# A change to a kernel

A Trainium2 kernel in raw Bass. Each change is traced through the code before it is run; then its result is given, and at the end why.

## The inputs

From the reference program:

~~~python
D_MODEL = 4096
BATCH = 1
SEQ = 256
DEPTH = 1
CHUNK = 64
Q_BLOCK = 128
HEAD_DIM = 128
ATTN_WIDTH = D_MODEL // 2
ATTN_HEADS = ATTN_WIDTH // HEAD_DIM
RNN_WIDTH = D_MODEL // 2
RNN_BLOCKS = 16
RNN_BLOCK_DIM = RNN_WIDTH // RNN_BLOCKS
CONV_W = 4
RG_C = 8.0
N_BRANCH = 2
EPS = 1e-6
IN_SPLITS = (ATTN_WIDTH, ATTN_WIDTH, ATTN_WIDTH, ATTN_WIDTH, ATTN_HEADS, RNN_WIDTH, RNN_WIDTH)
IN_COLS = sum(IN_SPLITS)
kernel_name = "hybrid_fox_rglru_gated_merge"
_drawn_inputs = setup_inputs
def setup_inputs(seed: int = 0) -> dict:
    key = jax.random.key(seed)
    ks = jax.random.split(key, 24)
    D = D_MODEL
    f32 = jnp.float32
    nrm = lambda k, shape, s: jax.random.normal(k, shape, f32) * s
    x = nrm(ks[0], (BATCH, SEQ, D), 1.0)
    c = nrm(ks[1], (BATCH, D), 1.0)
    w_ada = nrm(ks[2], (D, 3 * D), 0.5 * D ** -0.5)
    b_ada = nrm(ks[3], (3 * D,), 0.02)
    norm_w = 1.0 + nrm(ks[4], (D,), 0.02)
    w_in = nrm(ks[5], (D, IN_COLS), D ** -0.5)
    b_f = 3.0 + nrm(ks[6], (ATTN_HEADS,), 0.5)
    q_norm_w = 1.0 + nrm(ks[7], (HEAD_DIM,), 0.02)
    k_norm_w = 1.0 + nrm(ks[8], (HEAD_DIM,), 0.02)
    conv_w = nrm(ks[9], (CONV_W, RNN_WIDTH), CONV_W ** -0.5)
    conv_b = nrm(ks[10], (RNN_WIDTH,), 0.02)
    w_rg_a = nrm(ks[11], (RNN_BLOCKS, RNN_BLOCK_DIM, RNN_BLOCK_DIM), RNN_BLOCK_DIM ** -0.5)
    b_rg_a = nrm(ks[12], (RNN_WIDTH,), 0.02)
    w_rg_x = nrm(ks[13], (RNN_BLOCKS, RNN_BLOCK_DIM, RNN_BLOCK_DIM), RNN_BLOCK_DIM ** -0.5)
    b_rg_x = nrm(ks[14], (RNN_WIDTH,), 0.02)
    a_base = jax.random.uniform(ks[15], (RNN_WIDTH,), f32, 0.9, 0.999)
    sig_l = a_base ** (1.0 / RG_C)
    lru_lambda = jnp.log(sig_l) - jnp.log1p(-sig_l)
    w_br_attn = nrm(ks[16], (ATTN_WIDTH, D), ATTN_WIDTH ** -0.5)
    w_br_rnn = nrm(ks[17], (RNN_WIDTH, D), RNN_WIDTH ** -0.5)
    w_gate = nrm(ks[18], (D, N_BRANCH * D), D ** -0.5)
    b_gate = nrm(ks[19], (N_BRANCH * D,), 0.02)
    w_out = nrm(ks[20], (D, D), D ** -0.5)
    return {"x": x, "c": c, "w_ada": w_ada, "b_ada": b_ada, "norm_w": norm_w,
            "w_in": w_in, "b_f": b_f, "q_norm_w": q_norm_w, "k_norm_w": k_norm_w,
            "conv_w": conv_w, "conv_b": conv_b, "w_rg_a": w_rg_a, "b_rg_a": b_rg_a,
            "w_rg_x": w_rg_x, "b_rg_x": b_rg_x, "lru_lambda": lru_lambda,
            "w_br_attn": w_br_attn, "w_br_rnn": w_br_rnn, "w_gate": w_gate,
            "b_gate": b_gate, "w_out": w_out}
def setup_inputs(seed=0):
    import zlib
    import numpy as np
    out = dict(_drawn_inputs(seed))
    spreads = {}
    factors = {'b_ada': 3.884,
     'norm_w': 8.0,
     'b_f': 6.715,
     'q_norm_w': 8.0,
     'k_norm_w': 8.0,
     'conv_b': 6.569,
     'w_rg_a': 2.871,
     'b_rg_a': 64.0,
     'b_rg_x': 41.322,
     'b_gate': 21.846}
    for name, (base, spread) in spreads.items():
        noise = np.random.default_rng([zlib.crc32(name.encode()), seed]).standard_normal(out[name].shape)
        drawn = base * np.exp(spread * noise) if base else spread * noise
        out[name] = __import__('jax').numpy.asarray(drawn.astype(out[name].dtype))
    for name, factor in factors.items():
        out[name] = (out[name] * factor).astype(out[name].dtype)
    return out
~~~

## The kernel

This version passes the check below. Parts that the changes do not touch are left out, as marked.

~~~python
from contextlib import ExitStack
import concourse.bass as bass
from concourse import mybir
F32 = mybir.dt.float32
F32R = mybir.dt.float32r
ALU = mybir.AluOpType
ACT = mybir.ActivationFunctionType
AX = mybir.AxisListType
P = 128
D = 4096
SEQ = 256
NT = SEQ // P
KT = D // P
HEADS = 16
WIDTH = HEADS * P
BLOCKS = WIDTH // P
TAPS = 4
EPS = 1e-6
CW = 512
UK = 2
BPJ = CW // P
LAND = 4
PARTS = 2
ACCS = 2
CH = D // CW
GU = D // (UK * P)
RU = WIDTH // (UK * P)
XR_COL = 4 * WIDTH + HEADS
K_BLK, V_BLK, ZA_BLK, XR_BLK, ZR_BLK = 16, 32, 48, 64, 80
GROUPS = 8
ADA_T = D // P
KPG = KT // GROUPS
FIRST_SLOTS = 16
FIRST_ACC = 3
FIRST_BY_PE = (9, 17)
WARM = 28
RING = 3
ADA_NUM, ADA_DEN = 4, 5
READY = 8
LOG1P_TERMS = 7
RES_TILES = ADA_T
RES_SLOTS = 4
def ada_slot(i):
    return i * ADA_DEN // ADA_NUM
def ada_done(a):
    return a + 1 - sum(1 for p in FIRST_BY_PE if p <= a) + (a >= ADA_T - 1)
def ada_use(i):
    return max(min(i + 1, 3), ada_slot(i) - 1)
def group_last(g):
    return ada_use(g * ADA_T - 1)
def wave_plan(main=16, aux=8, least=3):
# ... lines 52 to 68 left out
PLAN = wave_plan()
ENDING = [j for j, _, k1 in PLAN if k1 == GU]
KINDS = [("za", ZA_BLK, 3 * WIDTH), ("q", 0, 0), ("k", K_BLK, WIDTH), ("v", V_BLK, 2 * WIDTH),
         ("zr", ZR_BLK, XR_COL + WIDTH), ("xr", XR_BLK, XR_COL)]
COLUMNS = {}
# ... lines 74 to 76 left out
JOBS = []
UNITS = []
def add_job(kind, index, units, k0):
    JOBS.append((kind, index, len(UNITS), units, k0))
    for i in range(units):
        UNITS.append((len(JOBS) - 1, k0 + i))
for job, k0, k1 in PLAN:
    add_job("w", (job, k0 == 0, k1 == GU), k1 - k0, k0)
N_A = len(UNITS)
# ... lines 86 to 88 left out
N_R = len(UNITS)
# ... lines 90 to 92 left out
N_O = len(UNITS)
for cc in range(CH):
    add_job("out", cc, GU, 0)
N_ALL = len(UNITS)
N_W_JOBS = len(PLAN)
def last_unit(j):
    return JOBS[j][2] + JOBS[j][3] - 1
FREED = []
# ... lines 101 to 108 left out
FINAL = {}
# ... lines 110 to 112 left out
def is_silu(j):
    kind, index, *_ = JOBS[j]
    return kind == "w" and index[2] and COLUMNS[index[0]][0] in ("za", "zr")
EMPTY_AT, SILU_AT = {}, {}
# ... lines 117 to 121 left out
N_F = group_last(GROUPS - 1) + READY + 1
# ... lines 123 to 131 left out
N_RQK = stat_u + 1
N_HEAD = max(N_RQK + 4, last_unit(FINAL["v", 3]) + 3)
HEAD_STEPS = ("turn", "score", "probs", "value", "y")
PE_ORDER = ("score", "value", "y", "probs", "turn")
ACT_ORDER = ("turn", "probs", "score", "y")
DVE_ORDER = ("score", "probs", "value", "y")
HEADS_AT = {}
# ... lines 139 to 141 left out
N_HEADS_END = max(HEADS_AT)
FROW_AT = {}
# ... lines 144 to 146 left out
RG_EVERY = 10
RSUM_AT = [N_R + (q + 1) * 2 * (GU + RU) for q in range(CH // 2)]
RG_START = [N_HEADS_END + 3 + RG_EVERY * n for n in range(BLOCKS)]
assert RG_START[-1] + RG_EVERY + 10 <= N_R + 5
MT_AT = {N_O - RU + 1 + 2 * k: k for k in range(CH)}
RES_AT = {}
# ... lines 153 to 155 left out
class Steps:
    def __init__(self, eng, sem):
        self.eng, self.sem, self.n = eng, sem, 0
        self.last = None
    def did(self, instruction, sem=None, value=None):
        if sem is None:
            self.n += 1
            instruction.then_inc(self.sem, 1)
            self.last = (self.sem, self.n)
        else:
            instruction.then_inc(sem, 1)
            self.last = (sem, value)
    def sync(self):
        if self.last is not None:
            self.eng.wait_ge(*self.last)
def build(nc, x, c, w_ada, b_ada, norm_w, w_in, b_f, q_norm_w, k_norm_w, conv_w, conv_b,
# ... lines 172 to 174 left out
    with ctx:
        top = [(nc.sbuf_base + 31) // 32 * 32]
        def region(nbytes):
            at = top[0]
            top[0] += (nbytes + 31) // 32 * 32
            assert top[0] <= nc.sbuf_usable_end
            return at
        def at(name, shape, dt, offset):
            return nc.alloc_sbuf_tensor_at(name, shape, dt, offset=offset)
        def psum(name, shape):
            return ctx.enter_context(nc.psum_tensor(name, shape, F32))
        def sem(name):
            return ctx.enter_context(nc.semaphore(name))
        K = 1024
        r_hi, r_lo = region(32 * K), region(32 * K)
        r_store = region(96 * K)
        r_land, r_whi, r_wlo = region(16 * K), region(8 * K), region(8 * K)
        r_scr = region(12 * K)
        h_hi = at("h_hi", [P, KT, NT, P], F32R, r_hi)
        h_lo = at("h_lo", [P, KT, NT, P], F32R, r_lo)
        acc = at("acc", [P, GROUPS, 2, CW], F32, r_hi)
        x_sq = at("x_sq", [P, D], F32, r_hi + 16 * K)
        xt = at("xt", [P, KT, NT, P], F32, r_lo)
        store = at("store", [P, 96, NT, P], F32, r_store)
        blk = lambda b: r_store + b * K
        x_full = at("x_full", [P, NT, D], F32, blk(0))
        ada_first = at("ada_first", [P, FIRST_SLOTS, 2, CW], F32, blk(32))
        ya_hi = at("ya_hi", [P, HEADS, NT, P], F32R, blk(0))
# ... lines 203 to 209 left out
        land = at("land", [P, LAND, UK, CW], F32, r_land)
        w_hi = at("w_hi", [P, PARTS, UK, CW], F32R, r_whi)
        w_lo = at("w_lo", [P, PARTS, UK, CW], F32R, r_wlo)
        raw1 = at("raw1", [P, P], F32, r_wlo)
        raw2 = at("raw2", [P, P], F32, r_wlo + 512)
        ident = at("ident", [P, P], F32, region(512))
        ones = at("ones", [P, P], F32, region(512))
        r_mask = region(512)
        mask = at("mask", [P, P], F32, r_mask)
        ones_r = at("ones_r", [P, P], F32R, r_mask)
        cols = at("cols", [P, P], F32, region(512))
        prm = at("prm", [P, P], F32, region(512))
        cvec = at("cvec", [P, ADA_T], F32, region(128))
        csig = at("csig", [P, ADA_T], F32, region(128))
        sp = at("sp", [P, 2, BLOCKS], F32, region(128))
        spt = at("spt", [P, 6, BLOCKS], F32, region(384))
        modc = at("modc", [P, 2, KPG], F32, region(32))
        rstd = at("rstd", [P, NT], F32, region(32))
        bf_col = at("bf_col", [16, 1], F32, region(32))
        f_col = at("f_col", [P, NT, HEADS], F32, region(128))
        mx = at("mx", [P, NT], F32, region(32))
        den = at("den", [P, 2, NT], F32, region(32))
        rden = at("rden", [P, 2, NT], F32, region(32))
        rqk = at("rqk", [P, 2 * HEADS, NT], F32, region(256))
        ada_ring = at("ada_ring", [P, RING, 2, CW], F32, r_scr)
        wf = at("wf", [P, KT, HEADS], F32, r_scr)
        wf_parts = at("wf_parts", [P, KT, 3, HEADS], F32R, r_scr + 2 * K)
        f_more = at("f_more", [HEADS, SEQ], F32, r_scr + 9 * K)
        lt = at("lt", [HEADS, 6, SEQ], F32, r_scr)
        ff = at("ff", [HEADS, SEQ], F32, r_scr + 6 * K)
        junk = at("junk", [P, P], F32, r_scr + 4 * K)
        qn = at("qn", [P, 2, NT, P], F32, r_scr)
# ... lines 242 to 261 left out
        ps_c = psum("ps_c", [P, 512])
        ps_d = psum("ps_d", [P, 512])
# ... lines 264 to 273 left out
        first_columns = lambda s, kk: (ps_c, ps_d)[kk // 2][:, (s * 2 + kk % 2) * P:(s * 2 + kk % 2 + 1) * P]
# ... lines 275 to 280 left out
        ada_used, ada_by_pe, dve_step = sem("ada_used"), sem("ada_by_pe"), sem("dve_step")
        c_in, small_in, bf_in = sem("c_in"), sem("small_in"), sem("bf_in")
        x_in = [sem(f"x_in{t}") for t in range(NT)]
        silu_c = sem("silu_c")
        consts, cols_t, cols_rdy = sem("consts"), sem("cols_t"), sem("cols_rdy")
        c_sig, ss_rdy, ms_rdy, rt_rdy, rstd_rdy = (sem("c_sig"), sem("ss_rdy"), sem("ms_rdy"),
                                                   sem("rt_rdy"), sem("rstd_rdy"))
        xs_rdy, xt_t, xt_rdy = sem("xs_rdy"), sem("xt_t"), sem("xt_rdy")
        colsum, mod_rdy, h_rnd, h_rdy = sem("colsum"), sem("mod_rdy"), sem("h_rnd"), sem("h_rdy")
        first_modc, first_mod = sem("first_modc"), sem("first_mod")
        sp_in, sp_e = sem("sp_in"), sem("sp_e")
        wf_in, wf_hi, wf_rdy, f_done, f_shift = (sem("wf_in"), sem("wf_hi"), sem("wf_rdy"),
                                                      sem("f_done"), sem("f_shift"))
        lf_in, lf_e, f_sum, f_kept = sem("lf_in"), sem("lf_e"), sem("f_sum"), sem("f_kept")
        f_zero, f_turned, f_cols, f_row_in, masked = (sem("f_zero"), sem("f_turned"), sem("f_cols"),
                                                      [sem(f"f_row_in{i}") for i in range(2)], sem("masked"))
# ... lines 297 to 310 left out
        res_used, racc_h, racc_rdy, ones_rdy = (sem("res_used"), sem("racc_h"), sem("racc_rdy"),
                                                sem("ones_rdy"))
# ... lines 313 to 318 left out
        rows = lambda w: w.rearrange("(k p) n -> p k n", p=P)
# ... lines 320 to 324 left out
        def weights(n):
            j, k = UNITS[n]
            kind, index = JOBS[j][:2]
            src, col = {"w": (w_in_v, 0), "ga": (w_gate_v, 0), "gr": (w_gate_v, D), "ba": (w_ba_v, 0),
                        "br": (w_br_v, 0), "out": (w_out_v, 0)}[kind]
            col += COLUMNS[index[0]][3] if kind == "w" else index * CW
            return src[:, k * UK:(k + 1) * UK, col:col + CW]
        mt_ps = ps_t[:].rearrange("p a b c d -> p (a b) c d")
        f_dram = nc.dram_tensor("f_dram", (HEADS, SEQ), F32).ap()
# ... lines 334 to 360 left out
            def load(n):
                if n >= LAND:
                    sp_.wait_ge(split_done, n - LAND + 1)
                sp_.dma_start(land[:, n % LAND], weights(n)).then_inc(landed[n % LAND], 16)
# ... lines 365 to 456 left out
        def _(act):
            def hi(n):
                act.wait_ge(landed[n % LAND], n // LAND * 16 + 16)
                if n >= PARTS:
                    act.wait_ge(hi_used, n - PARTS + 1)
                    act.wait_ge(split_done, n - PARTS + 1)
                act.activation(w_hi[:, n % PARTS], land[:, n % LAND], ACT.Copy).then_inc(hi_rdy, 1)
            def scale_x(i):
                for t in range(NT):
                    part = x_full[:, t, i * 1024:(i + 1) * 1024]
                    act.activation(part, part, ACT.Copy, scale=rstd[:, t:t + 1]).then_inc(xs_rdy, 1)
            def take_xt(i):
                act.wait_ge(xt_t, i + 1)
                act.activation(xt[:, 2 * i:2 * i + 2], turned_bank(i), ACT.Copy).then_inc(xt_rdy, 1)
            def round_h(g):
                act.wait_ge(mod_rdy, g)
                part = slice(g * KPG, (g + 1) * KPG)
                act.activation(h_hi[:, part], xt[:, part], ACT.Copy).then_inc(h_rnd, 1)
            def round_first(k):
                act.activation(h_hi[:, k].rearrange("p t d -> p (t d)"), xt[:, k].rearrange("p t d -> p (t d)"),
                               ACT.Identity, bias=modc[:, 0, k:k + 1], scale=modc[:, 1, k:k + 1]).then_inc(h_rnd, 1)
            def mod_first(k):
                part = xt[:, k].rearrange("p t d -> p (t d)")
                act.activation(part, part, ACT.Identity, bias=modc[:, 0, k:k + 1], scale=modc[:, 1, k:k + 1]
                               ).then_inc(first_mod, 1)
# ... lines 482 to 488 left out
            act.dma_start(raw2[0:64, :], conv_w.rearrange("t (a b) -> (t a) b", b=P)).then_inc(small_in, 16)
            act.dma_start(raw2[64:80, :], one(conv_b)).then_inc(small_in, 16)
            act.dma_start(raw2[80:96, :], one(b_rg_a)).then_inc(small_in, 16)
            act.dma_start(raw2[96:112, :], one(b_rg_x)).then_inc(small_in, 16)
            act.dma_start(raw2[112:128, :], one(lru_lambda)).then_inc(small_in, 16)
            act.dma_start(bf_col[:], b_f.rearrange("(a b) -> a b", b=1)).then_inc(bf_in, 16)
            for t in range(NT):
                act.wait_ge(x_in[t], 16)
                if t:
                    act.wait_ge(ss_rdy, t)
                act.activation(x_sq[:], x_full[:, t], ACT.Square, accum_out=mx[:, t:t + 1]).then_inc(ss_rdy, 1)
            act.wait_ge(ms_rdy, 1)
            act.activation(mx[:], mx[:], ACT.Sqrt).then_inc(rt_rdy, 1)
# ... lines 502 to 519 left out
            def head_step(step, h):
                if step == "turn":
# ... lines 522 to 524 left out
                    act.activation(qkt[:, 0], tq[:, 0:2].rearrange("p a b -> p (a b)"), ACT.Copy,
                                   scale=cols[:, 98:99]).then_inc(qkt_rdy, 1)
                    act.activation(qkt[:, 1], tq[:, 2:4].rearrange("p a b -> p (a b)"), ACT.Copy
                                   ).then_inc(qkt_rdy, 1)
# ... lines 529 to 546 left out
            def rg_step(off, n):
                if off == 6:
# ... lines 549 to 551 left out
                    act.activation(xc[:], rt[n % 2][:, 0:2].rearrange("p a b -> p (a b)"), ACT.Identity,
                                   bias=prm[:, 64 + n:65 + n], scale=prm[:, 48 + n:49 + n]).then_inc(tap0, 1)
                if off == RG_EVERY + 2:
                    act.wait_ge(rg_done, n + 1)
# ... lines 556 to 559 left out
                    act.wait_ge(ri_rdy, n * 4 + 1)
                    act.activation(th[:], ri[:, 0], ACT.Tanh, scale=sp[:, 0, n:n + 1]).then_inc(ri_rdy, 1)
                if off == RG_EVERY + 3:
                    act.activation(av[:], ri[:, 0], ACT.Exp, scale=sp[:, 1, n:n + 1]).then_inc(ri_rdy, 1)
                if off == RG_EVERY + 5:
                    act.wait_ge(m2_rdy, n + 1)
                    act.activation(bx[:], bx[:], ACT.Sqrt, scale=2.0).then_inc(mult_rdy, 1)
                if off == RG_EVERY + 7:
                    act.wait_ge(hh_rdy, n + 1)
                    act.activation(yr_hi[:, n].rearrange("p t d -> p (t d)"), hh[:], ACT.Copy).then_inc(yr_h, 1)
            def mt_round(k):
                act.wait_ge(mt_t, k + 1)
                act.activation(h_hi[:, k * BPJ:(k + 1) * BPJ], mt_ps, ACT.Copy).then_inc(mt_h, 1)
            n_stat = n_silu = 0
            for n in range(PARTS, N_ALL):
# ... lines 575 to 577 left out
                    act.wait_ge(unit_done, n - PARTS + 1)
                    b0 = COLUMNS[JOBS[j][1][0]][2]
                    act.activation(store[:, b0:b0 + BPJ].rearrange("p b t d -> p t b d"),
                                   ps_acc[:, j % ACCS].rearrange("p t (b d) -> p t b d", d=P), ACT.Copy
                                   ).then_inc(acc_copied, 1)
                for g in range(1, GROUPS):
                    if n == group_last(g) + 5:
                        round_h(g)
                if n == N_F + 2:
                    act.wait_ge(wf_in, 16)
                    act.activation(wf_parts[:, :, 0], wf[:], ACT.Copy).then_inc(wf_hi, 1)
                if n == N_F + 7:
                    act.wait_ge(f_done, 1)
                    act.activation(f_more[:], bank4[2 * HEADS:3 * HEADS, 0:SEQ], ACT.Copy).then_inc(f_shift, 1)
                if n == N_F + 8:
                    act.wait_ge(lf_in, 1)
                    act.activation(lt[:, 1], lt[:, 0], ACT.Exp, scale=-1.0).then_inc(lf_e, 1)
                    act.wait_ge(sp_in, 1)
                    act.activation(spt[:, 1], spt[:, 0], ACT.Exp, scale=-1.0).then_inc(sp_e, 1)
                for jq, b, t in STATS_AT.get(n, []):
                    act.wait_ge(acc_free, FREED[jq][1])
# ... lines 599 to 621 left out
                    rg_step(n - RG_START[b], b)
                if N_A <= n < N_O + 3:
                    g, u = divmod(n - N_A, GU + RU)
                    if u == GU + 2:
                        act.wait_ge(acc_free, FREED[N_W_JOBS + 2 * g][1])
                        act.activation(gate[:], gate[:], ACT.Sigmoid).then_inc(gate_rdy, 1)
                if n == N_R:
                    act.activation(ones_r[:], ones[:], ACT.Copy).then_inc(ones_rdy, 1)
                if n + 2 in RSUM_AT:
                    q = RSUM_AT.index(n + 2)
                    act.wait_ge(res_used, (q + 1) * RES_TILES)
                    if q:
                        act.wait_ge(rsum, q)
                    act.activation(racc_hi[:], racc[:], ACT.Copy).then_inc(racc_h, 1)
                if n - 2 in MT_AT:
                    mt_round(MT_AT[n - 2])
        @block.vector
        def _(dve):
            st = Steps(dve, dve_step)
            def lo(n):
                dve.wait_ge(hi_rdy, n + 1)
                if n >= PARTS:
                    dve.wait_ge(unit_done, n - PARTS + 1)
                dve.tensor_tensor(w_lo[:, n % PARTS], land[:, n % LAND], w_hi[:, n % PARTS].bitcast(F32),
                                  ALU.subtract).then_inc(split_done, 1)
            def ada(a):
                g, t = divmod(a, ADA_T)
                flat = acc[:, g or FIRST_ACC].rearrange("p s n -> p (s n)")
                if g == 0:
                    dve.wait_ge(ada_first_in[t % FIRST_SLOTS], t // FIRST_SLOTS * 16 + 16)
                    src = ada_first[:, t % FIRST_SLOTS].rearrange("p s n -> p (s n)")
                else:
                    b = a - ADA_T
                    dve.wait_ge(ada_in[b % RING], b // RING * 16 + 16)
                    src = ada_ring[:, b % RING].rearrange("p s n -> p (s n)")
                if a == ADA_T - 1:
                    dve.wait_ge(ada_used, ada_done(a) - 2)
                    for part in (slice(0, CW // 2), slice(CW // 2, CW)):
                        sums = acc[:, FIRST_ACC, :, part]
                        dve.scalar_tensor_tensor(sums, ada_first[:, t % FIRST_SLOTS, :, part], cvec[:, t:t + 1], sums,
                                                 ALU.mult, ALU.add).then_inc(ada_used, 1)
                    return
                if t == 0:
                    ins = dve.tensor_scalar(flat, src, cvec[:, 0:1], None, ALU.mult)
                else:
                    dve.wait_ge(ada_used, ada_done(a) - 1)
                    ins = dve.scalar_tensor_tensor(flat, src, cvec[:, t:t + 1], flat, ALU.mult, ALU.add)
                ins.then_inc(ada_used, 1)
            def mod_columns(k0, k1, bank, sums, *signal):
                if k0 < KPG:
                    found = bank[:].rearrange("p (s k n) -> p s k n", s=2, k=2)[:, :, :, 0]
                else:
                    found = bank[:, 0:2 * KPG].rearrange("p (s k) -> p s k", s=2)
                dve.wait_ge(colsum, sums)
                part = slice(k0 % KPG, k0 % KPG + k1 - k0)
                bias = cols[:, 0:2 * KT].rearrange("p (s k) -> p s k", s=2)
                st.did(dve.tensor_tensor(modc[:, :, part], found, bias[:, :, k0:k1], ALU.add))
                st.sync()
                st.did(dve.scalar_tensor_tensor(modc[:, 1, part], modc[:, 1, part], 1.0,
                                                cols[:, 2 * KT + k0:2 * KT + k1], ALU.add, ALU.mult), *signal)
            def mod_tile(k):
                part = xt[:, k].rearrange("p t d -> p (t d)")
                kk = k % KPG
                return dve.tensor_scalar(part, part, modc[:, 1, kk:kk + 1], modc[:, 0, kk:kk + 1], ALU.mult, ALU.add)
            def mod_tiles(g):
                if g > 1:
                    dve.wait_ge(mod_rdy, g - 1)
                else:
                    dve.wait_ge(h_rdy, 3)
                mod_columns(g * KPG, (g + 1) * KPG, ps_c, g + 2)
                st.sync()
                dve.wait_ge(xt_rdy, KT // 2)
                for k in range(g * KPG, (g + 1) * KPG):
                    ins = mod_tile(k)
                ins.then_inc(mod_rdy, 1)
            def low_part(k0, k1):
                dve.tensor_tensor(h_lo[:, k0:k1], xt[:, k0:k1], h_hi[:, k0:k1].bitcast(F32), ALU.subtract
                                  ).then_inc(h_rdy, 1)
            def low_tiles(g):
                dve.wait_ge(h_rnd, g + 4)
                dve.wait_ge(mod_rdy, g)
                low_part(g * KPG, (g + 1) * KPG)
            def log1p_ratio(t):
                st.did(dve.tensor_scalar(t(2), t(1), 2.0, None, ALU.add))
                st.sync()
                st.did(dve.reciprocal(t(2), t(2)))
            def log1p_square(t):
                st.sync()
                st.did(dve.tensor_tensor(t(3), t(1), t(2), ALU.mult))
                st.sync()
                st.did(dve.tensor_tensor(t(4), t(3), t(3), ALU.mult))
                st.sync()
                st.did(dve.tensor_scalar(t(2), t(4), 1.0 / (2 * LOG1P_TERMS + 1), None, ALU.mult))
            def log1p_terms(t, top, low):
                for k in range(top, low - 1, -1):
                    st.sync()
                    st.did(dve.scalar_tensor_tensor(t(2), t(2), 1.0 / (2 * k + 1), t(4), ALU.add, ALU.mult))
            def log1p_end(t):
                st.sync()
                st.did(dve.scalar_tensor_tensor(t(2), t(2), 1.0, t(3), ALU.add, ALU.mult))
# ... lines 722 to 725 left out
            def params():
                dve.wait_ge(cols_t, 1)
                st.did(dve.tensor_copy(cols[:, 0:98], bank4[:, 0:98]))
                dve.wait_ge(cols_t, 2)
                st.did(dve.tensor_copy(prm[:], bank5[:, 0:P]))
                st.sync()
                st.did(dve.scalar_tensor_tensor(cols[:, 98:99], cols[:, 96:97], float(P) ** -0.5,
                                                cols[:, 97:98], ALU.mult, ALU.mult), cols_rdy, 1)
                st.did(dve.scalar_tensor_tensor(spt[:, 0], prm[:, 112:128], -1.0, prm[:, 112:128], ALU.mult,
                                                ALU.max), sp_in, 1)
# ... lines 736 to 814 left out
            def silu_mul(j):
                b0 = COLUMNS[JOBS[j][1][0]][2]
                part = store[:, b0:b0 + BPJ]
                dve.tensor_tensor(part, ps_acc[:, j % ACCS].rearrange("p t (b d) -> p b t d", d=P), part,
                                  ALU.mult).then_inc(acc_free, 1)
# ... lines 820 to 851 left out
            def head_pre(h):
                if h:
                    dve.wait_ge(turned, h)
                qk = store[:, 0:2 * HEADS].rearrange("p (s b) t d -> p s b t d", s=2)
                r = rqk[:].rearrange("p (s b) t -> p s b t", s=2)
                for s in range(2):
                    dve.tensor_tensor(qn[:, s], qk[:, s, h], r[:, s, h].unsqueeze(2).to_broadcast([P, NT, P]),
                                      ALU.mult).then_inc(qn_rdy, 1)
# ... lines 860 to 934 left out
            def mt_lo(k):
                dve.wait_ge(mt_h, k + 1)
                dve.tensor_tensor(h_lo[:, k * BPJ:(k + 1) * BPJ], mt_ps,
                                  h_hi[:, k * BPJ:(k + 1) * BPJ].bitcast(F32), ALU.subtract).then_inc(mt_rdy, 1)
            ada_at = {}
            for i in range((GROUPS - 1) * ADA_T):
                ada_at.setdefault(ada_use(i), []).append(ADA_T + i)
            n_silu = 0
            for n in range(N_ALL):
# ... lines 944 to 950 left out
                        empty(j)
                if n in SILU_AT:
                    n_silu += 1
                    dve.wait_ge(z_sig, n_silu)
                    silu_mul(SILU_AT[n])
                for g in range(1, GROUPS):
                    if n == group_last(g) + 3:
                        mod_tiles(g)
                    if n == group_last(g) + 6:
                        low_tiles(g)
                for a in ada_at.get(n, []):
                    ada(a)
                if n == N_F + 3:
                    dve.wait_ge(wf_hi, 1)
                    dve.tensor_tensor(wf_parts[:, :, 2], wf[:], wf_parts[:, :, 0].bitcast(F32),
                                      ALU.subtract).then_inc(wf_rdy, 1)
                f_step(n - N_F)
                softplus(n - N_F - 22)
                if n == N_RQK:
                    dve.wait_ge(stat, 2 * HEADS * NT)
                    dve.tensor_scalar(rqk[:], rqk[:], 1.0 / P, EPS, ALU.mult, ALU.add).then_inc(stat_ms, 1)
                if n == N_RQK + 2:
                    dve.wait_ge(stat_sq, 1)
# ... lines 974 to 1007 left out
        def _(pe):
            def left(n):
                j, k = UNITS[n]
                parts = {"ba": (ya_hi, ya_lo), "br": (yr_hi, yr_lo)}.get(JOBS[j][0], (h_hi, h_lo))
                return [lambda kk, t, part=part: part[:, k * UK + kk, t] for part in parts]
            def unit(n):
                j, k = UNITS[n]
                l_hi, l_lo = left(n)
                first, last = n == JOBS[j][2], n == last_unit(j)
                par = j % ACCS
                if first and j >= ACCS:
                    who, count = FREED[j - ACCS]
                    pe.wait_ge(freed_sem[who], count)
                pe.wait_ge(hi_rdy, n + 1)
                if n == N_ALL - 1:
                    last_unit_by_rows(par, l_hi, l_lo, n)
                    return
                if n < UK:
                    for kk in range(UK):
                        pe.wait_ge(h_rnd, n * UK + kk + 1)
                        for t in range(NT):
                            pe.matmul(ps_acc[:, par, t], l_hi(kk, t), w_hi[:, n % PARTS, kk], start=first and kk == 0,
                                      stop=False)
                    pe.wait_ge(split_done, n + 1)
                    low = [(kk, t) for kk in range(UK) for t in range(NT)]
                    for kk, t in low[:-1]:
                        pe.matmul(ps_acc[:, par, t], l_hi(kk, t), w_lo[:, n % PARTS, kk], start=False, stop=False)
                    for kk in range(UK):
                        pe.wait_ge(h_rdy, 3 if n else kk + 1)
                        for t in range(NT):
                            ins = pe.matmul(ps_acc[:, par, t], l_lo(kk, t), w_hi[:, n % PARTS, kk], start=False,
                                            stop=last and (kk, t) == (UK - 1, 0))
                    ins.then_inc(hi_used, 1)
                    kk, t = low[-1]
                    pe.matmul(ps_acc[:, par, t], l_hi(kk, t), w_lo[:, n % PARTS, kk], start=False, stop=last
                              ).then_inc(unit_done, 1)
                    return
                for kk in range(UK):
                    for t in range(NT):
                        pe.matmul(ps_acc[:, par, t], l_hi(kk, t), w_hi[:, n % PARTS, kk],
                                  start=first and kk == 0, stop=False)
                        ins = pe.matmul(ps_acc[:, par, t], l_lo(kk, t), w_hi[:, n % PARTS, kk], start=False,
                                        stop=False)
                ins.then_inc(hi_used, 1)
                low_weights(n, par, l_hi, last)
            def low_weights(n, par, l_hi, last):
                pe.wait_ge(split_done, n + 1)
                for kk in range(UK):
                    for t in range(NT):
                        ins = pe.matmul(ps_acc[:, par, t], l_hi(kk, t), w_lo[:, n % PARTS, kk],
                                        start=False, stop=last and kk == UK - 1)
                ins.then_inc(unit_done, 1)
            def last_unit_by_rows(par, l_hi, l_lo, n):
                for t in range(NT):
                    for kk in range(UK):
                        pe.matmul(ps_acc[:, par, t], l_hi(kk, t), w_hi[:, n % PARTS, kk], start=False, stop=False)
                        pe.matmul(ps_acc[:, par, t], l_lo(kk, t), w_hi[:, n % PARTS, kk], start=False, stop=False)
                    if t == 0:
                        pe.wait_ge(split_done, n + 1)
                    for kk in range(UK):
                        ins = pe.matmul(ps_acc[:, par, t], l_hi(kk, t), w_lo[:, n % PARTS, kk],
                                        start=False, stop=kk == UK - 1)
                    ins.then_inc(unit_done, 1)
            def first_tile(a, kks):
                pe.wait_ge(ada_first_in[a % FIRST_SLOTS], a // FIRST_SLOTS * 16 + 16)
                for kk in kks:
                    for s in range(2):
                        ins = pe.matmul(first_columns(s, kk)[:, 0:1],
                                        ada_first[:, a % FIRST_SLOTS, s, kk * P:(kk + 1) * P], cvec[:, a:a + 1],
                                        start=a == FIRST_BY_PE[0] and s == 0 and kk % (KPG // 2) == 0, stop=False,
                                        skip_group_check=True)
                return ins
            def first_sums(kks):
                for kk in kks:
                    for s in range(2):
                        ins = pe.matmul(first_columns(s, kk), acc[:, FIRST_ACC, s, kk * P:(kk + 1) * P], ones[:],
                                        start=False, stop=True, skip_group_check=True)
                ins.then_inc(colsum, 1)
            def sum_ada(g):
                pe.wait_ge(ada_used, ada_done((g + 1) * ADA_T - 1))
                if g > 1:
                    pe.wait_ge(mod_rdy, g - 1)
                else:
                    pe.wait_ge(first_modc, 2)
                for s in range(2):
                    for kk in range(KPG):
                        ins = pe.matmul(ps_c[:, s * KPG + kk:s * KPG + kk + 1], acc[:, g, s, kk * P:(kk + 1) * P],
                                        ones[:, 0:1], start=True, stop=True)
                ins.then_inc(colsum, 1)
            def f_product():
                pe.wait_ge(wf_rdy, 1)
                pe.wait_ge(f_zero, 1)
                for k in range(KT):
                    h_parts = [a[:, k].rearrange("p t n -> p (t n)") for a in (h_hi, h_lo)]
                    pe.matmul(bank4[0:3 * HEADS, 0:SEQ], wf_parts[:, k].rearrange("p c h -> p (c h)"), h_parts[0],
                              start=k == 0, stop=False, skip_group_check=True)
                    ins = pe.matmul(bank4[0:HEADS, 0:SEQ], wf_parts[:, k, 0], h_parts[1], start=False,
                                    stop=k == KT - 1, skip_group_check=True)
                ins.then_inc(f_done, 1)
# ... lines 1107 to 1169 left out
            def mt_turn(k):
                if k:
                    pe.wait_ge(mt_rdy, k)
                pe.wait_ge(gate_used, k + 1)
                for kk in range(BPJ):
                    for t in range(NT):
                        ins = pe.transpose(mt_ps[:, kk, t], merged[:, k, t, kk * P:(kk + 1) * P], ident[:])
                ins.then_inc(mt_t, 1)
            def turn_x(i):
                pe.wait_ge(xs_rdy, (i // 4 + 1) * NT)
                if i >= 4:
                    pe.wait_ge(xt_rdy, i - 3)
                for kk in range(2):
                    for t in range(NT):
                        k = 2 * i + kk
                        ins = pe.transpose(turned_bank(i)[:, kk, t], x_full[:, t, k * P:(k + 1) * P], ident[:])
                ins.then_inc(xt_t, 1)
# ... lines 1187 to 1191 left out
            for i in range(KT // 2):
                turn_x(i)
                if i in (3, 9):
                    first_tile(FIRST_BY_PE[i // 6], range(KPG)).then_inc(ada_by_pe, 1)
            pe.wait_ge(cols_rdy, 1)
            pe.wait_ge(ada_first_in[(ADA_T - 4) % FIRST_SLOTS], (ADA_T - 4) // FIRST_SLOTS * 16 + 16)
            for _ in range(WARM):
                pe.transpose(bank5[:, 0:P], ident[:], ident[:])
            for half in range(2):
                pe.wait_ge(ada_used, ada_done(ADA_T - 2) + 1 + half)
                first_sums(range(half * KPG // 2, (half + 1) * KPG // 2))
            for _ in range(WARM // 4):
                pe.transpose(bank5[:, 0:P], ident[:], ident[:])
            groups_seen = 0
            for n in range(N_ALL):
# ... lines 1207 to 1212 left out
                if n == N_R + GU:
                    pe.wait_ge(yr_rdy, BLOCKS)
                if N_O <= n < N_O + GU and k % 2 == 0:
                    pe.wait_ge(mt_rdy, k // 2 + 1)
                unit(n)
                for g in range(1, GROUPS):
                    if n == group_last(g):
                        sum_ada(g)
                if n == N_F + 4:
                    f_product()
                if n == N_F + 19:
                    pe.wait_ge(f_sum, 1)
                    for t in range(NT):
# ... lines 1226 to 1232 left out
                    rg_step(n - RG_START[b], b)
                if n in RSUM_AT:
                    q = RSUM_AT.index(n)
                    pe.wait_ge(racc_rdy, q + 1)
                    if q:
                        pe.wait_ge(rg_rdy, 2 * q)
                    else:
                        pe.wait_ge(ones_rdy, 1)
                    for i, bank in enumerate((ps_c, ps_d)):
                        pe.matmul(bank[:], ones_r[:], racc_hi[:, i * CW:(i + 1) * CW], start=True, stop=False)
                        ins = pe.matmul(bank[:], ones_r[:], racc_lo[:, i * CW:(i + 1) * CW], start=False, stop=True)
                    ins.then_inc(rsum, 1)
                if n in MT_AT:
                    mt_turn(MT_AT[n])
_INS = ["x", "c", "w_ada", "b_ada", "norm_w", "w_in", "b_f", "q_norm_w", "k_norm_w", "conv_w", "conv_b",
        "w_rg_a", "b_rg_a", "w_rg_x", "b_rg_x", "lru_lambda", "w_br_attn", "w_br_rnn", "w_gate", "b_gate",
        "w_out"]
def kernel(**inputs):
# ... lines 1251 to 1255 left out
    for name in _INS:
        a = np.ascontiguousarray(inputs[name])
        arrays[f"in_{name}"] = a
        args.append(nc.dram_tensor(f"in_{name}", a.shape, mybir.dt.from_np(a.dtype), kind="ExternalInput").ap())
    out = nc.dram_tensor("out_y", (1, SEQ, D), F32, kind="ExternalOutput").ap()
# ... lines 1261 to 1264 left out
~~~

## The check

Each version is built for the chip and then run in the instruction-level simulator with its race detector on. The run must end, and the outputs must be finite and agree with the reference within bounds. A version can fail by a data race, a semaphore race, a deadlock, NaN or inf, wrong values, a read of memory that it has not written, or a refusal by the build. The simulator fills memory that was never written with NaN and refuses most reads of bytes that still belong to an earlier tile. The race detector takes semaphore waits and drains, with what follows from them, as order. Queue order serves between TensorE's matmuls and transposes, except in the row-tile case below; on another engine it does not order a compute instruction's write after an earlier compute instruction's read, whatever the distance. It also counts as data races, when nothing orders them, two engines on one PSUM bank and 32-partition quadrant, reads included; two matmuls from different row tiles of one tiling mode into one bank and quadrant; and two Pool instructions in which different Q7 cores both read or both write the same 16 partitions, the cores being counted from each operand's start partition. A wait on an engine's compute instruction covers its earlier compute instructions. Most reads of SBUF or PSUM bytes last written under another tensor's name are refused, padding included.

## Change 1, to the kernel above

~~~diff
--- before.py
+++ after.py
@@ -36,7 +36,8 @@
 WARM = 28
 RING = 3
 ADA_NUM, ADA_DEN = 4, 5
-READY = 8
+READY = 9
+WIDE = (1, 2, 3, 4, 5, 7)
 LOG1P_TERMS = 7
 RES_TILES = ADA_T
 RES_SLOTS = 4
@@ -193,6 +194,7 @@
         h_hi = at("h_hi", [P, KT, NT, P], F32R, r_hi)
         h_lo = at("h_lo", [P, KT, NT, P], F32R, r_lo)
         acc = at("acc", [P, GROUPS, 2, CW], F32, r_hi)
+        acc_lo = at("acc_lo", [P, GROUPS, 2, CW], F32R, r_hi)
         x_sq = at("x_sq", [P, D], F32, r_hi + 16 * K)
         xt = at("xt", [P, KT, NT, P], F32, r_lo)
         store = at("store", [P, 96, NT, P], F32, r_store)
@@ -213,10 +215,10 @@
         raw1 = at("raw1", [P, P], F32, r_wlo)
         raw2 = at("raw2", [P, P], F32, r_wlo + 512)
         ident = at("ident", [P, P], F32, region(512))
-        ones = at("ones", [P, P], F32, region(512))
-        r_mask = region(512)
-        mask = at("mask", [P, P], F32, r_mask)
-        ones_r = at("ones_r", [P, P], F32R, r_mask)
+        r_ones = region(512)
+        ones = at("ones", [P, P], F32, r_ones)
+        ones_r = at("ones_r", [P, P], F32R, r_ones)
+        mask = at("mask", [P, P], F32, region(512))
         cols = at("cols", [P, P], F32, region(512))
         prm = at("prm", [P, P], F32, region(512))
         cvec = at("cvec", [P, ADA_T], F32, region(128))
@@ -232,6 +234,8 @@
         rden = at("rden", [P, 2, NT], F32, region(32))
         rqk = at("rqk", [P, 2 * HEADS, NT], F32, region(256))
         ada_ring = at("ada_ring", [P, RING, 2, CW], F32, r_scr)
+        acc_hi = {g: at(f"acc_hi{g}", [P, 2, CW], F32R, r_hi + (g + 2) * 4 * K if g + 2 < GROUPS else r_scr + 8 * K)
+                  for g in WIDE}
         wf = at("wf", [P, KT, HEADS], F32, r_scr)
         wf_parts = at("wf_parts", [P, KT, 3, HEADS], F32R, r_scr + 2 * K)
         f_more = at("f_more", [HEADS, SEQ], F32, r_scr + 9 * K)
@@ -287,6 +291,7 @@
                                                    sem("rt_rdy"), sem("rstd_rdy"))
         xs_rdy, xt_t, xt_rdy = sem("xs_rdy"), sem("xt_t"), sem("xt_rdy")
         colsum, mod_rdy, h_rnd, h_rdy = sem("colsum"), sem("mod_rdy"), sem("h_rnd"), sem("h_rdy")
+        sums_hi, sums_lo, modc_rdy = sem("sums_hi"), sem("sums_lo"), sem("modc_rdy")
         first_modc, first_mod = sem("first_modc"), sem("first_mod")
         sp_in, sp_e = sem("sp_in"), sem("sp_e")
         wf_in, wf_hi, wf_rdy, f_done, f_shift = (sem("wf_in"), sem("wf_hi"), sem("wf_rdy"),
@@ -468,8 +473,22 @@
             def take_xt(i):
                 act.wait_ge(xt_t, i + 1)
                 act.activation(xt[:, 2 * i:2 * i + 2], turned_bank(i), ACT.Copy).then_inc(xt_rdy, 1)
+            def round_sums(g):
+                if g == GROUPS - 1:
+                    act.wait_ge(ada_used, ada_done(GROUPS * ADA_T - 1))
+                else:
+                    act.wait_ge(ada_used, ada_done((g + 1) * ADA_T - 1))
+                act.activation(acc_hi[g][:], acc[:, g], ACT.Copy).then_inc(sums_hi, 1)
+            def mod_tiles(g, kks):
+                act.wait_ge(modc_rdy, g)
+                if g == 1:
+                    act.wait_ge(xt_rdy, KT // 2)
+                for kk in kks:
+                    part = xt[:, g * KPG + kk].rearrange("p t d -> p (t d)")
+                    act.activation(part, part, ACT.Identity, bias=modc[:, 0, kk:kk + 1], scale=modc[:, 1, kk:kk + 1]
+                                   ).then_inc(mod_rdy, 1)
             def round_h(g):
-                act.wait_ge(mod_rdy, g)
+                act.wait_ge(mod_rdy, g * KPG)
                 part = slice(g * KPG, (g + 1) * KPG)
                 act.activation(h_hi[:, part], xt[:, part], ACT.Copy).then_inc(h_rnd, 1)
             def round_first(k):
@@ -492,6 +511,8 @@
             act.dma_start(raw2[96:112, :], one(b_rg_x)).then_inc(small_in, 16)
             act.dma_start(raw2[112:128, :], one(lru_lambda)).then_inc(small_in, 16)
             act.dma_start(bf_col[:], b_f.rearrange("(a b) -> a b", b=1)).then_inc(bf_in, 16)
+            act.wait_ge(consts, 3)
+            act.activation(ones_r[:], ones[:], ACT.Copy).then_inc(ones_rdy, 1)
             for t in range(NT):
                 act.wait_ge(x_in[t], 16)
                 if t:
@@ -581,7 +602,13 @@
                                    ps_acc[:, j % ACCS].rearrange("p t (b d) -> p t b d", d=P), ACT.Copy
                                    ).then_inc(acc_copied, 1)
                 for g in range(1, GROUPS):
+                    if n == group_last(g) + 1 and g in WIDE:
+                        round_sums(g)
+                    if n == group_last(g) + 4:
+                        mod_tiles(g, range(KPG // 2))
                     if n == group_last(g) + 5:
+                        mod_tiles(g, range(KPG // 2, KPG))
+                    if n == group_last(g) + 6:
                         round_h(g)
                 if n == N_F + 2:
                     act.wait_ge(wf_in, 16)
@@ -625,8 +652,6 @@
                     if u == GU + 2:
                         act.wait_ge(acc_free, FREED[N_W_JOBS + 2 * g][1])
                         act.activation(gate[:], gate[:], ACT.Sigmoid).then_inc(gate_rdy, 1)
-                if n == N_R:
-                    act.activation(ones_r[:], ones[:], ACT.Copy).then_inc(ones_rdy, 1)
                 if n + 2 in RSUM_AT:
                     q = RSUM_AT.index(n + 2)
                     act.wait_ge(res_used, (q + 1) * RES_TILES)
@@ -675,7 +700,17 @@
                 dve.wait_ge(colsum, sums)
                 part = slice(k0 % KPG, k0 % KPG + k1 - k0)
                 bias = cols[:, 0:2 * KT].rearrange("p (s k) -> p s k", s=2)
-                st.did(dve.tensor_tensor(modc[:, :, part], found, bias[:, :, k0:k1], ALU.add))
+                if k0 // KPG in WIDE:
+                    turned_sums = acc[:, k0 // KPG]
+                    for i, rows in enumerate((ps_c, ps_d)):
+                        st.did(dve.transpose(turned_sums[:, i], rows[:]))
+                    st.sync()
+                    for q in range(P // 32):
+                        own = slice(q * 32, q * 32 + 32)
+                        found = turned_sums[own].rearrange("p s (k b) -> p s k b", k=KPG)[:, :, :, q * 32]
+                        st.did(dve.tensor_tensor(modc[own, :, part], found, bias[own, :, k0:k1], ALU.add))
+                else:
+                    st.did(dve.tensor_tensor(modc[:, :, part], found, bias[:, :, k0:k1], ALU.add))
                 st.sync()
                 st.did(dve.scalar_tensor_tensor(modc[:, 1, part], modc[:, 1, part], 1.0,
                                                 cols[:, 2 * KT + k0:2 * KT + k1], ALU.add, ALU.mult), *signal)
@@ -683,23 +718,21 @@
                 part = xt[:, k].rearrange("p t d -> p (t d)")
                 kk = k % KPG
                 return dve.tensor_scalar(part, part, modc[:, 1, kk:kk + 1], modc[:, 0, kk:kk + 1], ALU.mult, ALU.add)
-            def mod_tiles(g):
+            def mod_group(g):
                 if g > 1:
-                    dve.wait_ge(mod_rdy, g - 1)
+                    dve.wait_ge(mod_rdy, (g - 1) * KPG)
                 else:
                     dve.wait_ge(h_rdy, 3)
-                mod_columns(g * KPG, (g + 1) * KPG, ps_c, g + 2)
-                st.sync()
-                dve.wait_ge(xt_rdy, KT // 2)
-                for k in range(g * KPG, (g + 1) * KPG):
-                    ins = mod_tile(k)
-                ins.then_inc(mod_rdy, 1)
+                mod_columns(g * KPG, (g + 1) * KPG, ps_c, g + 2, modc_rdy, g)
+            def low_sums(g):
+                dve.wait_ge(sums_hi, WIDE.index(g) + 1)
+                dve.tensor_tensor(acc_lo[:, g], acc[:, g], acc_hi[g][:].bitcast(F32), ALU.subtract).then_inc(sums_lo, 1)
             def low_part(k0, k1):
                 dve.tensor_tensor(h_lo[:, k0:k1], xt[:, k0:k1], h_hi[:, k0:k1].bitcast(F32), ALU.subtract
                                   ).then_inc(h_rdy, 1)
             def low_tiles(g):
                 dve.wait_ge(h_rnd, g + 4)
-                dve.wait_ge(mod_rdy, g)
+                dve.wait_ge(mod_rdy, g * KPG)
                 low_part(g * KPG, (g + 1) * KPG)
             def log1p_ratio(t):
                 st.did(dve.tensor_scalar(t(2), t(1), 2.0, None, ALU.add))
@@ -954,9 +987,11 @@
                     dve.wait_ge(z_sig, n_silu)
                     silu_mul(SILU_AT[n])
                 for g in range(1, GROUPS):
+                    if n == group_last(g) + 1 and g in WIDE:
+                        low_sums(g)
                     if n == group_last(g) + 3:
-                        mod_tiles(g)
-                    if n == group_last(g) + 6:
+                        mod_group(g)
+                    if n == group_last(g) + 7:
                         low_tiles(g)
                 for a in ada_at.get(n, []):
                     ada(a)
@@ -1078,17 +1113,25 @@
                                         skip_group_check=True)
                 return ins
             def first_sums(kks):
+                pe.wait_ge(ones_rdy, 1)
                 for kk in kks:
                     for s in range(2):
                         ins = pe.matmul(first_columns(s, kk), acc[:, FIRST_ACC, s, kk * P:(kk + 1) * P], ones[:],
                                         start=False, stop=True, skip_group_check=True)
                 ins.then_inc(colsum, 1)
             def sum_ada(g):
-                pe.wait_ge(ada_used, ada_done((g + 1) * ADA_T - 1))
                 if g > 1:
-                    pe.wait_ge(mod_rdy, g - 1)
+                    pe.wait_ge(modc_rdy, g - 1)
                 else:
                     pe.wait_ge(first_modc, 2)
+                if g in WIDE:
+                    pe.wait_ge(sums_lo, WIDE.index(g) + 1)
+                    for s, rows in enumerate((ps_c, ps_d)):
+                        pe.matmul(rows[:], ones_r[:], acc_hi[g][:, s], start=True, stop=False)
+                        ins = pe.matmul(rows[:], ones_r[:], acc_lo[:, g, s], start=False, stop=True)
+                    ins.then_inc(colsum, 1)
+                    return
+                pe.wait_ge(ada_used, ada_done((g + 1) * ADA_T - 1))
                 for s in range(2):
                     for kk in range(KPG):
                         ins = pe.matmul(ps_c[:, s * KPG + kk:s * KPG + kk + 1], acc[:, g, s, kk * P:(kk + 1) * P],
@@ -1216,7 +1259,7 @@
                     pe.wait_ge(mt_rdy, k // 2 + 1)
                 unit(n)
                 for g in range(1, GROUPS):
-                    if n == group_last(g):
+                    if n == group_last(g) + (g in WIDE):
                         sum_ada(g)
                 if n == N_F + 4:
                     f_product()
@@ -1236,8 +1279,6 @@
                     pe.wait_ge(racc_rdy, q + 1)
                     if q:
                         pe.wait_ge(rg_rdy, 2 * q)
-                    else:
-                        pe.wait_ge(ones_rdy, 1)
                     for i, bank in enumerate((ps_c, ps_d)):
                         pe.matmul(bank[:], ones_r[:], racc_hi[:, i * CW:(i + 1) * CW], start=True, stop=False)
                         ins = pe.matmul(bank[:], ones_r[:], racc_lo[:, i * CW:(i + 1) * CW], start=False, stop=True)
~~~

### Trace

1. The diff in order.
   - `READY` 8 to 9, which feeds `N_F` and the unprinted `wave_plan`. New `WIDE`.
   - `acc_lo` (F32R) over all of `acc`.
   - `ones_r` moves from the bytes of `mask` to the bytes of `ones`.
   - `acc_hi[g]`: 4 KiB each, in `r_hi` slots 3 to 7 for g=1..5, and at `r_scr + 8K` for g=7.
   - Semaphores `sums_hi`, `sums_lo`, `modc_rdy`.
   - ACT: `round_sums`, `mod_tiles` (`mod_rdy` now counts tiles), `round_h` one step later, and the `ones_r` copy moved to the start behind `consts` 3.
   - DVE: `mod_columns` with transposes of `ps_c` and `ps_d`; `mod_group`, `low_sums`; `low_tiles` at +7.
   - PE: `first_sums` waits on `ones_rdy`; wide `sum_ada` is one unit later; the later `ones_rdy` wait is gone.

2. Schedule numbers. `ada_use(31)` = 38 - 1 = 37, so `group_last(1)` = 37. The next ones are 77, 117, 157, 197, 237 and 277. `N_F` = 277 + 9 + 1 = 287. How `wave_plan` uses `READY` is left out.

3. Does `acc_hi[g]` collide with a live `acc` slot? `acc_hi[1]` lies on slot 3.
   - Group 0 used slot 3 as `FIRST_ACC`, and PE read it in `first_sums`. ACT writes at n=38, after `hi` waits on `hi_used` from later PE work.
   - Group 3 first writes slot 3 at i=64: 80 - 1 = 79. By then DVE has waited `colsum` 3 at step 40, which covers PE's reads and, through `sums_lo`, DVE's own read.
   - Middle: `acc_hi[3]` is on slot 5, written at 118; `acc[5]` starts at i=128, use 159.
   - Last in `r_hi`: `acc_hi[5]` is on slot 7, written at 198; `acc[7]` starts at i=192, use 239. These close.

4. Does `acc_hi[7]` overwrite a ring tile still in use? `r_scr + 8K` is ring slot 2, last used by b=221. `round_sums(7)` waits for `ada_done(255)`, the whole count, so every ring read is finished. `f_more` at +9K is written at N_F+7 = 294, behind `f_done`, long after unit 278. Closed for the printed names.

5. Order within one wide group, g=1.
   - ACT at 38 waits for all of group 1 and increments `sums_hi` to 1.
   - DVE waits `sums_hi >= 1`, writes `acc_lo[:, 1]` in place of `acc[:, 1]`, and increments `sums_lo`.
   - PE after unit 38 waits `sums_lo >= 1`, reads both parts by the names that wrote them, and raises `colsum` to 3.
   - DVE at 40 waits `g + 2` = 3. For g=7, `WIDE.index(7) + 1` = 6, the sixth increment. Counts agree.

6. Can this chain hang? DVE step 38 waits on ACT's step 38, which needs `ada` from DVE step 37. DVE runs `low_sums` before the next `ada`. PE's unit 38 comes before its sum. ACT at +4 needs `modc_rdy` from DVE +3, which needs PE +1. No cycle appears in the printed lines.

7. Do the transposes give the right columns? The ones matmul leaves `rows[p, n]` = sum[n] on all partitions. The Trainium skill's VectorE page says a DVE transpose works on independent 32x32 blocks, so out[p, 32b+j] = sum[32b + p%32]. For quadrant q and tile k the read is column 128k + 32q, giving sum[128k + 32q + p%32] = sum[128k + p]. The values are right for q=0 and q=3 alike. Operands of each add start in one quadrant. A transpose with PSUM input is not ruled out there, though the page's table lists only an SBUF destination, which `acc` satisfies.

8. PSUM and `modc`. PE's g=1 writes to `ps_c` and `ps_d` wait on `first_modc` 2, and later groups on `modc_rdy` g-1, issued after the transposes. Before rewriting `modc`, DVE waits `mod_rdy` (g-1)*4, matching four ACT increments per group. `round_h` waits g*4, and `h_rnd` g+4 is unchanged. `st.sync()` separates transposes, adds and the final scale. Closed.

9. Precision. `acc_hi` is the rounded sum and `acc_lo` the remainder; both multiply exact ones into one accumulation. No wrong value follows.

10. Who last wrote `ones` before each read? Now `ones = at("ones", [P, P], F32, r_ones)` and `ones_r = at("ones_r", [P, P], F32R, r_ones)` are two tensors at the same 512 bytes per partition. ACT runs `act.activation(ones_r[:], ones[:], ACT.Copy)` after `consts` 3. This reads `ones` under the name that holds it, then all 512 bytes are last written as `ones_r`.

11. Does a read as `ones` follow? `first_sums` has `pe.wait_ge(ones_rdy, 1)` and then `pe.matmul(first_columns(s, kk), acc[...], ones[:], ...)`. The wait makes the read come after the in-place write on every schedule. It removes the race, but guarantees that the bytes belong to `ones_r`. The value is still 1.0, yet the check refuses this read of bytes last written under another tensor's name. A second such read is the non-wide g=6 `sum_ada`, with `ones[:, 0:1]` at unit 237. No printed line rewrites `ones` between.

12. Is the old placement subject to this? Before, `ones_r` lay over `mask` and was written at `n == N_R`; `ones` had its own bytes and no writer after its fill. So the conflict comes with the move. `acc_lo` escapes it: after `low_sums`, slot g is next read as `acc_lo`, and the later read as `acc` follows the transposes written under `acc`.

13. Does the early copy wait suffice? The three `consts` increments are in lines left out, so that `ones` is filled by 3 cannot be confirmed. A shortfall would hang or race there, but nothing printed points to it.

14. Weighing. The buffers, counts and transposed columns hold in the printed lines. The certain fault is the read of `ones[:]` in `first_sums`, before the first weight unit's matmul and ordered after the `ones_r` write by its own wait. The g=6 read would be second. The forecast is a refused read of bytes that belong to another tensor.

Verdict before the run: it reads memory that it has not written, or goes out of bounds (chance of passing: 12 in 100).

### Result

The version read memory that it had not written, or went out of bounds.

~~~text
RuntimeError: Attempt to read data for sbuf tensor ones_72 (id: 29) accessed memory that's potentially conflicting with
  - ones_r_73 (line 184, 
~~~

## Trying a fix

Steps 10 and 11 found this fault: `ones_72` is `ones`, and `ones_r_73` its overlay; the message is cut after `line 184,`. A repair must read the shared bytes under their last writer's name, in `first_sums` and in `sum_ada` for g=6, without new space.

~~~diff
--- before.py
+++ after.py
@@ -1117,5 +1117,6 @@
                 for kk in kks:
                     for s in range(2):
-                        ins = pe.matmul(first_columns(s, kk), acc[:, FIRST_ACC, s, kk * P:(kk + 1) * P], ones[:],
+                        ins = pe.matmul(first_columns(s, kk), acc[:, FIRST_ACC, s, kk * P:(kk + 1) * P],
+                                        ones_r[:].bitcast(F32),
                                         start=False, stop=True, skip_group_check=True)
                 ins.then_inc(colsum, 1)
@@ -1136,5 +1137,5 @@
                     for kk in range(KPG):
                         ins = pe.matmul(ps_c[:, s * KPG + kk:s * KPG + kk + 1], acc[:, g, s, kk * P:(kk + 1) * P],
-                                        ones[:, 0:1], start=True, stop=True)
+                                        ones_r[:, 0:1].bitcast(F32), start=True, stop=True)
                 ins.then_inc(colsum, 1)
             def f_product():
~~~

Both printed matmuls now read `ones_r`, whose write `first_sums` already awaits through `ones_rdy`, and the g=6 sum follows in PE order. `bitcast(F32)` keeps the plain F32 product with exact ones, and no count or space total changes. The main risk is a read of `ones` in a left-out line, which would be refused in the same way; the wide sums, not yet reached, may also hide a fault. Chance of passing: 72 in 100.

The patched version passed the check.

The run confirms that no refused read is left, in the simulator; the patched version was not run on a chip. The two hunks were not tested apart. The patch only quiets the check: the same bytes are read after the same wait, and no overlap or part of the change is given up. "A repair must read the shared bytes" is too strong: a region of its own for `ones_r` would also do, if it fits.

## Why change 1 failed

The deciding rule is the check's own: most reads of bytes last written under another tensor's name are refused, this matmul's among them, however well a wait orders them. Before the change the copy to `ones_r` fell on the bytes of `mask`, and only at `n == N_R`, so it did not touch `ones`. By the code a chip would read the same ordered bytes before and after the repair, so only the checker objects.

The trace in hindsight. The forecast was right. Step 11 decided it, with step 10 giving the shared bytes. The message does not name the reading instruction; `first_sums` is the likely one, since group 6 in `sum_ada` comes much later. Step 2 left `wave_plan` open and step 13 left the `consts` count open, both on left-out lines. The pass of the patched version settles these for the simulator. The `acc_hi` slots, the counts, the transposed columns and the split sums passed there too. The PSUM input of the transpose in step 7, which that step closed on no rule against it, also passed in the simulator.

To carry over. When a change places a second tensor on the bytes of an existing one and writes them under the new name, list every later read under the old name that has no write under the old name in between. A wait that orders such a read after the copy does not help with this checker, which also needs the name of the last writer.
